# A change to a kernel

A Trainium2 kernel in Tile. Each change is traced through the code before it is run; then its result is given, and at the end why.

## The inputs

From the reference program:

~~~python
D_MODEL = 1024
BATCH = 1
SEQ = 512
DEPTH = 1
CTX_LEN = 256
GRID_W = 64
HEAD_DIM = 128
N_Q_HEADS = D_MODEL // HEAD_DIM
N_KV_HEADS = N_Q_HEADS // 4
GQA_GROUP = N_Q_HEADS // N_KV_HEADS
ROPE_AXIS_DIM = HEAD_DIM // 2
ROPE_THETA = 10000.0
Q_BLOCK = 128
CONV_DIM = D_MODEL
CONV_WIDTH = 31
PEER_HEADS = 8
PEER_N_KEYS = 128
PEER_EXPERTS = PEER_N_KEYS * PEER_N_KEYS
PEER_TOPK = 16
PEER_KEY_DIM = 256
PEER_HALF = PEER_KEY_DIM // 2
PEER_CHUNK = 128
N_MOD = 6
EPS = 1e-6
Q_W = N_Q_HEADS * HEAD_DIM
KV_W = N_KV_HEADS * HEAD_DIM
IN_SPLITS = (Q_W, Q_W + KV_W, Q_W + 2 * KV_W, Q_W + 2 * KV_W + 2 * CONV_DIM, Q_W + 2 * KV_W + 2 * CONV_DIM + D_MODEL)
IN_W = IN_SPLITS[-1] + D_MODEL
N_MIXERS = 4
HEAD_DIM_2 = 64
N_Q_HEADS_2 = D_MODEL // HEAD_DIM_2
N_KV_HEADS_2 = 4
GQA_GROUP_2 = N_Q_HEADS_2 // N_KV_HEADS_2
ATTN_Q_DIM = N_Q_HEADS_2 * HEAD_DIM_2
ATTN_KV_DIM = N_KV_HEADS_2 * HEAD_DIM_2
ATTN_IN_DIM = ATTN_Q_DIM + 2 * ATTN_KV_DIM
SWA_WINDOW = 128
def setup_inputs(seed=0):
    out = dict(first_inputs(seed))
    for name, value in second_inputs(seed + 1).items():
        if name != "x":
            out[name + "_2"] = value
    return out
def setup_inputs(seed=0):
    import zlib
    import numpy as np
    out = dict(_drawn_inputs(seed))
    spreads = {}
    factors = {'ctx': 4.949,
     'b_mod': 3.969,
     'norm1_g': 2.966,
     'q_norm_g': 8.0,
     'k_norm_g': 8.0,
     'conv_b': 8.0,
     'conv_ln_g': 3.062,
     'conv_ln_b': 8.0,
     'norm_mix_2': 5.83,
     'norm_ffn_2': 4.054,
     'swa_sinks_2': 30.808}
    for name, (base, spread) in spreads.items():
        noise = np.random.default_rng([zlib.crc32(name.encode()), seed]).standard_normal(out[name].shape)
        drawn = base * np.exp(spread * noise) if base else spread * noise
        out[name] = __import__('jax').numpy.asarray(drawn.astype(out[name].dtype))
    for name, factor in factors.items():
        out[name] = (out[name] * factor).astype(out[name].dtype)
    return out
~~~

## The kernel

This version passes the check below. Parts that the changes do not touch are left out, as marked.

~~~python
import math
from contextlib import ExitStack
import numpy as np
import concourse.bass as bass
import concourse.tile as tile
from concourse import mybir
from concourse._compat import with_exitstack
from concourse.masks import make_identity
F32 = mybir.dt.float32
F32R = mybir.dt.float32r
I32 = mybir.dt.int32
BF = mybir.dt.bfloat16
# ... lines 13 to 15 left out
AX = mybir.AxisListType
T = 512
D = 1024
NK = 8
TC = 256
NT = 4
# ... lines 22 to 33 left out
MODS = (10, 20, 30, 40)
# ... lines 35 to 42 left out
PC = {}
# ... lines 44 to 46 left out
    PC[_n] = slice(_o, _o + _w)
    _o += _w
NPC = _o
# ... lines 50 to 57 left out
class Pace:
# ... lines 59 to 64 left out
        self.eng = {"PE": nc.tensor, "V": nc.vector, "S": nc.scalar}
# ... lines 66 to 127 left out
    def fill(self, key, start):
        while True:
            qs = [q for q in self.q[key][self.inner[key]:] if q]
            for q in qs:
                if q[0][4] <= self.t[key] or (self.t[key] + q[0][0] <= start + (SLACK if q is self.q[key][0] else BULK)
                                              and self.ready(q[0][2], key) <= self.t[key] + 0.1):
                    self.pop(key, q)
                    break
            else:
                r, _, q = min(((self.ready(q[0][2], key), i, q) for i, q in enumerate(qs)), default=(math.inf, 0, ()))
                if not q or max(r, self.t[key]) + q[0][0] > start + (SLACK if q is self.q[key][0] else BULK):
                    return
                self.pop(key, q)
    def catch_up(self, key):
        for q in self.q[key]:
            while q and self.ready(q[0][2], key) <= self.t[key]:
                self.pop(key, q)
    def pop(self, key, q):
        was, self.inner[key] = self.inner[key], 1 + next(i for i, x in enumerate(self.q[key]) if x is q)
        item = q.pop(0)
        more = item[1]()
        if isinstance(more, tuple):
            q.insert(0, (more[0], item[1], self.name(more[1])) + item[3:])
        self.inner[key] = was
    def name(self, tile):
        return tile.tensor.name if hasattr(tile, "tensor") else tile
    def later(self, items, tile, tag=None, level=1, deadline=1e9, key="V"):
        self.q[key][level].extend((c, f, self.name(tile), tag, deadline) for c, f in items)
    def run(self, steps, tag=None, level=1):
        c, tile = next(steps)
        self.later([(c, lambda: next(steps, None))], tile, tag, level)
    def need(self, tag, key="V"):
        for q in self.q[key]:
            while any(x[3] == tag for x in q):
                self.pop(key, q)
    def flush(self, levels=3):
        while any(q for x in self.q.values() for q in x[:levels]):
            for key in ("PE", "V"):
                for q in self.q[key][:levels]:
                    while q:
                        self.pop(key, q)
    def ring(self, key, bufs, tile):
        r = self.rings.setdefault(key, [])
        n = tile.tensor.name
        r.append(n)
        if len(r) > bufs:
            self.done[n] = (self.used.get(r.pop(0), 0.0), None)
        return tile
    def load(self, tile):
        n = tile.tensor.name
        start = max(self.t["D"], self.ready(n, "D"))
        self.t["D"] = start + math.prod(tile.shape) * 4 / 350e3
# ... lines 180 to 186 stand in the diff
    nc = tc.nc
    pace = Pace(nc)
    V, S, PE, G = pace.engine("V"), pace.engine("S"), pace.engine("PE"), nc.gpsimd
    dbg = dbg or {}
    PSUM = bass.MemoryType.PSUM
    hand = ExitStack()
    hand.enter_context(tc.manual_schedule())
    class pool:
        def __init__(self, stack, name, bufs=1, **kw):
            self.name, self.bufs = name, bufs
            self.p = stack.enter_context(tc.tile_pool(name=name, bufs=bufs, reuse_waits="tile", **kw))
        def tile(self, shape, dt, name, tag=None, bufs=None):
            kw = {k: v for k, v in (("tag", tag), ("bufs", bufs)) if v}
            return pace.ring((self.name, tag or name), bufs or self.bufs, self.p.tile(shape, dt, name=name, **kw))
    const = pool(ctx, "const")
    stream = pool(ctx, "stream")
    sm = pool(ctx, "small", 4)
    dram = ctx.enter_context(tc.tile_pool(name="dram", bufs=1, space=bass.MemoryType.DRAM))
    slab = pool(ctx, "slab", 5)
    ps_mm = pool(ctx, "ps_mm", 2, space=PSUM)
    def sl(shape, dt, name):
        return slab.tile(shape, dt, name=name, tag="slab")
# ... lines 209 to 215 left out
    def mm_tile(n=512):
        return ps_mm.tile([128, n], F32, name="mm", tag="mm")
    def mm3(o, ah, al, bh, bl, start, stop):
        PE.matmul(o, ah, bh, start=start, stop=False)
        PE.matmul(o, ah, bl, start=False, stop=False)
        PE.matmul(o, al, bh, start=False, stop=stop)
    def split(hi, lo, src):
        S.copy(hi, src)
        V.tensor_sub(lo, src, hi.bitcast(F32))
    def wraw(src, shape, into=None):
        t = stream.tile(shape, F32, name="raw", tag="raw", bufs=3) if into is None else into
        nc.sync.dma_start(t, src)
        pace.load(t)
        return t
    def wcols(w, c0, n=256):
        return w.rearrange("(k p) c -> p k c", p=128)[:, :, c0:c0 + n]
    class Weights:
# ... lines 233 to 240 stand in the diff
            n, self.np = self.np, self.np + 1
            src = self.srcs[n]
            self.load()
            raw = self.raw[n]
            if len(src) > 2 and src[2] is None:
                self.held.append(self.raw.pop(n))
                self.ready[n] = raw
# ... lines 248 to 255 left out
            parts = [slice(k, k + m) for k in range(0, src[1][1], m)]
            def high(ks):
                return lambda: S.copy(hi[:, ks], raw[:, ks])
            def low(ks, last):
                def f():
                    V.tensor_sub(lo[:, ks], raw[:, ks], hi[:, ks].bitcast(F32))
                    if last:
                        self.raw.pop(n)
                        self.load()
# ... lines 265 to 267 left out
            later([(0.0, high(ks)) for ks in parts], raw, tag, True, due - 2)
            later([(1.1, low(ks, ks is parts[-1])) for ks in parts], hi, tag, True, due)
        def release(self, r):
            self.held = [x for x in self.held if x is not r]
            self.load()
        def ahead(self, n, us):
            while self.np < min(self.i + n, len(self.srcs)):
                self.prep(us)
        def next(self, us=5.0, keep=False, ahead=1):
            r = self.ready.pop(self.i - 1, None)
            if r is not None and not isinstance(r, tuple) and not keep:
                self.release(r)
            self.load()
            if self.np == self.i:
                self.prep(0.0)
            need(("w", id(self), self.i))
            self.i += 1
            self.ahead(ahead, us)
            return self.ready[self.i - 1]
    def cols256(w, c0):
        return (wcols(w, c0), [128, 8, 256])
    def later(items, tile, tag=None, first=False, deadline=1e9, key="V"):
        pace.later(items, tile, tag, 0 if first else 1, deadline, key)
    need = pace.need
    def rstd_of(ss, n, dim):
        sd = sm.tile([128, n], F32, name="sd", tag=f"sd{n}")
        S.activation(sd, ss, AF.Sqrt, bias=eps, scale=1.0 / dim)
# ... lines 295 to 299 left out
        S.activation(scr, x, AF.Square, accum_out=ss)
        return rstd_of(ss, 1, D)
    def block_T(w, b, hi, lo, n=T, mid=()):
        ps = mm_tile()
        for k in range(NK):
            for k_, f in mid:
                if k_ == k:
                    f()
            mm3(ps[:, :n], w[0][:, k, b * 128:b * 128 + 128], w[1][:, k, b * 128:b * 128 + 128],
                hi[:, k, 0:n], lo[:, k, 0:n], k == 0, k == NK - 1)
        pace.fill("V", pace.t["PE"])
        return ps
    def part_T(w, b, hi, lo, cols, ps=None):
        ps = mm_tile() if ps is None else ps
# ... lines 314 to 319 left out
        ps = mm_tile(256)
# ... lines 321 to 360 left out
    def row_of(dst, col, tmp, h):
        ps = mm_tile()
        for j in range(4):
            d = tmp.tile([128, 128], F32, name="diag", tag="w2", bufs=4)
            V.tensor_scalar(d, ident, col[:, 4 * h + j:4 * h + j + 1], None, op0=ALU.mult)
            PE.matmul(ps[:, j * 128:j * 128 + 128], ones, d, start=True, stop=True)
        S.copy(dst[:, h * 512:h * 512 + 512], ps)
    pcol = const.tile([128, NPC], F32, name="pcol")
    nc.scalar.dma_start(pcol, A["pcol"])
    w_mod, w_in = A["w_mod"], A["w_in"]
    x_v = A["x"].rearrange("(t p) d -> p t d", p=128)
    ctx_v = A["ctx"].rearrange("(t p) d -> p t d", p=128)
    xt = sl([128, NT, D], F32, "xt")
# ... lines 374 to 377 left out
    def ffn_pieces():
        r = []
        for f0, f1 in FH:
            for fc in range(f0 // 2, f1 // 2):
                r += [cols256(A["w_gu"], fc * 256), cols256(A["w_gu"], DFF + fc * 256) + ((lambda: up_tiles(),) if not fc else ())]
            for d in range(2):
                for kb in range(f0, f1, 4):
                    n = min(4, f1 - kb)
                    r.append((w_dn[:, kb:kb + n, d * 512:d * 512 + 512], [128, n, 512]))
        return r
    def peer_pieces():
# ... lines 389 to 391 left out
        for s, j in enumerate(DSEQ):
            r += fresh(s + 1) + [(pv[:, 2 * j:2 * j + 2, :], [128, 2, D])]
            if s in MODS:
                r.append(mod_w(20 + MODS.index(s)))
        return r
    def mod_w(c):
        return (wcols(w_mod, c * 256), [128, 8, 256], None)
    wp = Weights([cols256(w_in, c) for c in (2560, 1536, 1024, 2816, 1792, 1280, 0, 3072, 2048, 256)]
                 + [x for c in range(4) for x in (cols256(w_in, 3584 + c * 256), mod_w(8 + c))
                    + tuple(cols256(w_in, x) for x in {1: (512,), 2: (3328, 2304), 3: (768,)}.get(c, ()))]
                 + [x for c in range(4) for x in (cols256(w_in, 4608 + c * 256), mod_w(12 + 2 * c), mod_w(13 + 2 * c))]
# ... lines 403 to 412 left out
                    for c in range(2) for d in range(2)]
                 + ffn_pieces())
    ident = const.tile([128, 128], F32, name="ident")
    make_identity(nc, ident)
    ones = const.tile([128, 128], F32, name="ones")
# ... lines 418 to 435 stand in the diff
    with ExitStack() as mx:
        wk = pool(mx, "mixwk", 2)
        px = ExitStack()
# ... lines 439 to 460 stand in the diff
                V.tensor_tensor(mod1[:, js, :], pcs[c][:, c_ // 4, :, :],
                                pcol[:, j0 + 2 * c_:j0 + 2 * c_ + 2, None].to_broadcast([128, 2, 2]), op=ALU.add)
# ... lines 463 to 508 stand in the diff
        for k in range(NK):
            ps = ps_tr.tile([128, T], F32, name="tr", tag="tr")
# ... lines 511 to 518 stand in the diff
        nc.scalar.dma_start(ct_, ctx_v)
        def scaled(y, src, sc, sh, use_act):
            if use_act:
                S.activation(y, src, AF.Identity, scale=sc, bias=sh)
            else:
                V.tensor_scalar(y, src, sc, sh, op0=ALU.mult, op1=ALU.add)
        def hx_blocks(c):
            for k in (2 * c, 2 * c + 1):
# ... lines 527 to 546 stand in the diff
        for t in range(2):
            r = rms_rows(ct_[:, t, :], w2([128, D], BF, "scr"))
            V.tensor_scalar(ct_[:, t, :], ct_[:, t, :], r, None, op0=ALU.mult)
        cacc_ = []
        GB = 4
        ng = [0, 0]
        def tap_list(j, g):
            def first():
                if not cacc_:
                    cacc_.append(sl([128, NK, T], F32, "cacc"))
                V.tensor_scalar(cacc_[0][:, j, :], g[:, 0:T], dw[:, j, 0:1], pcol[:, PC["cb"]][:, j:j + 1],
                                op0=ALU.mult, op1=ALU.add)
            def other(t):
                def f():
                    acc = cacc_[0][:, j, :]
                    V.scalar_tensor_tensor(acc, g[:, t:t + T], dw[:, j, t:t + 1], acc, op0=ALU.mult, op1=ALU.add)
# ... lines 563 to 580 stand in the diff
                g = wk.tile([128, T + 2 * PAD], F32, name="g", tag="g", bufs=GB)
                G.memset(g[:, 0:PAD], 0.0)
                G.memset(g[:, PAD + T:], 0.0)
                V.scalar_tensor_tensor(g[:, PAD:PAD + T], sig[b], 1.0, ps, op0=ALU.add, op1=ALU.mult)
                lists.append(tap_list(2 * jj + b, g))
            later([x for p in zip(*lists) for x in p], g)
        ropes = {}
        def rope_tables(nm):
            ct = kq[:, 2560:3072].rearrange("p (t d) -> p t d", t=NT)
            st = kq[:, 3072:3584].rearrange("p (t d) -> p t d", t=NT)
            nc.scalar.dma_start(ct, A["rcos"])
            nc.scalar.dma_start(st, A["rsin"])
            g = w2([128, 128], F32, "rg")
            nc.scalar.dma_start(g, row(nm + "g"))
            V.tensor_tensor(ct, ct, g[:, None, :].to_broadcast([128, NT, 128]), op=ALU.mult)
            gv = g.rearrange("p (a b c) -> p a b c", a=2, b=2)
            for t in range(NT):
# ... lines 598 to 601 left out
        def head_list(nat, n, use):
            ss = sm.tile([128, n], F32, name="hss", tag=f"hss{n}")
            sq = [w2([128, 4, 128], F32, "hsq") for i in range(0, n, 4)]
# ... lines 605 to 608 left out
            def sums():
                for i in range(0, n, 4):
                    V.tensor_reduce(ss[:, i:i + 4], sq[i // 4], axis=AX.X, op=ALU.add)
                sd = sm.tile([128, n], F32, name="sd", tag=f"sd{n}")
                S.activation(sd, ss, AF.Sqrt, bias=eps, scale=1.0 / 128)
                box.append(sd)
# ... lines 615 to 619 left out
        def rope_list(nat, nm, rq=None):
            n3 = nat.rearrange("p t (h d) -> p (t h) d", d=128)
            ct, st = ropes[nm]
            def use(r):
                if rq is None:
                    V.tensor_tensor(n3, n3, r[:, :, None].to_broadcast([128, 8, 128]), op=ALU.mult)
                else:
                    V.tensor_scalar(rq, r, SCALE, None, op0=ALU.mult)
            def rot(h):
                def f():
                    nv = nat[:, :, h * 128:h * 128 + 128]
                    n5 = nv.rearrange("p t (a b c) -> p t a b c", a=2, b=2)
                    s5 = st.rearrange("p t (a b c) -> p t a b c", a=2, b=2)
                    tmp = w2([128, NT, 2, 2, 32], F32, "rtmp")
                    for b in range(2):
                        V.tensor_tensor(tmp[:, :, :, b, :], n5[:, :, :, 1 - b, :], s5[:, :, :, b, :], op=ALU.mult)
                    V.tensor_tensor(nv, nv, ct, op=ALU.mult)
                    V.tensor_tensor(nv, nv, tmp.rearrange("p t a b c -> p t (a b c)"), op=ALU.add)
                return f
            return head_list(n3, 8, use) + [(2.0, rot(0)), (2.0, rot(1))]
        kT_hi = kv.tile([128, 2, T + TC], F32R, name="kT_hi")
        kT_lo = kv.tile([128, 2, T + TC], F32R, name="kT_lo")
        v_hi = kv.tile([128, 6, 256], F32R, name="v_hi")
# ... lines 643 to 650 stand in the diff
                PE.transpose(ps[:, t * 128:t * 128 + 128], ct_[:, t, k * 128:k * 128 + 128], ident)
# ... lines 652 to 661 stand in the diff
        kc = kk[:, 4:6, :].rearrange("p t (h d) -> p (t h) d", d=128)
        def ctx_keys(r):
            kg = w2([128, 128], F32, "rg")
            nc.scalar.dma_start(kg, row("kg"))
            V.tensor_tensor(kc, kc, r[:, :, None].to_broadcast([128, 4, 128]), op=ALU.mult)
            V.tensor_tensor(kc, kc, kg[:, None, :].to_broadcast([128, 4, 128]), op=ALU.mult)
        later(rope_list(kk[:, 0:4, :], "k") + head_list(kc, 4, ctx_keys), kq, "k", True)
        w = wp.next()
        for t in range(6):
            split(v_hi[:, t, :], v_lo[:, t, :], kv_rows(w, t))
        need("k")
        rope_tables("q")
        rq = rt.tile([128, 4, 8], F32, name="rq")
        def keys_T(h, a, b):
            ps = ps_tr.tile([128, 512], F32, name="tr", tag="tr")
            for t in range(a, b):
                PE.transpose(ps[:, (t - a) * 128:(t - a) * 128 + 128], kk[:, t, h * 128:h * 128 + 128], ident)
            split(kT_hi[:, h, a * 128:b * 128], kT_lo[:, h, a * 128:b * 128], ps[:, :(b - a) * 128])
        qcs, qTs = {}, {}
        def queries(c):
            w = wp.next()
            qc = kq[:, (0 if c % 2 else 1536):(1024 if c % 2 else 2560)].rearrange("p (t d) -> p t d", t=NT)
            for t in range(NT):
                S.copy(qc[:, t, :], block_N(w, t, hx_hi, hx_lo))
            later(rope_list(qc, "q", rq[:, c, :]), kq, f"q{c}", True)
            qcs[c] = qc
        def transposed(h):
            need(f"q{h // 2}")
            qc = qcs[h // 2]
            ps = mm_tile()
            for t in range(NT):
                PE.transpose(ps[:, t * 128:t * 128 + 128], qc[:, t, h % 2 * 128:h % 2 * 128 + 128], ident)
            qT_hi = wk.tile([128, T], F32R, name="qT_hi", tag="qT", bufs=4)
            qT_lo = wk.tile([128, T], F32R, name="qT_lo", tag="qT", bufs=4)
# ... lines 696 to 698 left out
        conv_in(2, mid=lambda i: [(4, lambda: keys_T(i // 2, *((0, 4), (4, 6))[i % 2]))])
        o = sl([128, NK, T], F32, "o")
        def scores(h, t2):
# ... lines 702 to 704 left out
            for tt in range(2):
                t = 2 * t2 + tt
                qh, ql = qT_hi[:, t * 128:t * 128 + 128], qT_lo[:, t * 128:t * 128 + 128]
                own, con = (slice(0, 512), slice(512, 768)) if tt == 0 else (slice(256, 768), slice(0, 256))
                mm3(sp[:, tt, own], qh, ql, kT_hi[:, kvh, 0:512], kT_lo[:, kvh, 0:512], True, True)
                mm3(sp[:, tt, con], qh, ql, kT_hi[:, kvh, 512:768], kT_lo[:, kvh, 512:768], True, True)
            return sp
        def softmax_max(h, t2, sp):
            rs_ = rq[:, h // 2, :].rearrange("p (t h) -> p t h", h=2)[:, 2 * t2:2 * t2 + 2, h % 2]
            mx_ = sm.tile([128, 2], F32, name="mx2")
            V.tensor_reduce(mx_, sp, axis=AX.X, op=ALU.max)
# ... lines 716 to 718 left out
        def softmax_exp(tt, soft, sp, rs_, nmx):
            if not tt:
                soft += [[], sm.tile([128, 2], F32, name="den2")]
            p = wk.tile([128, 768], F32, name="p", tag="p", bufs=2)
            S.activation(p, sp[:, tt, :], AF.Exp, bias=nmx[:, tt:tt + 1], scale=rs_[:, tt:tt + 1],
                         accum_out=soft[1][:, tt:tt + 1])
            soft[0].append(p)
# ... lines 726 to 730 left out
        def probs_T(ps_, pt, tt, k3):
            pp = ps_p.tile([128, 3, 128], F32, name="pp", tag="pp")
            for k in range(3):
                kc_ = (3 * k3 + k + 2 * tt) % 6 * 128
                PE.transpose(pp[:, k, :], ps_[tt][:, kc_:kc_ + 128], ident)
            ks, qs = slice(k3 * 3, k3 * 3 + 3), slice(tt * 128, tt * 128 + 128)
            split(pt[:, 0, ks, qs], pt[:, 1, ks, qs], pp)
        def values(h, pt):
            kvh = h // 4
            po = mm_tile(256)
            for k in range(6):
                mm3(po, v_hi[:, k, kvh * 128:kvh * 128 + 128], v_lo[:, k, kvh * 128:kvh * 128 + 128],
                    pt[:, 0, k, :], pt[:, 1, k, :], k == 0, k == 5)
            return po
        transposed(0)
        px.close()
        ps_s = pool(mx, "ps_s", 1, space=PSUM)
        ps_p = pool(mx, "ps_p", 3, space=PSUM)
# ... lines 749 to 753 left out
        transposed(1)
        gw = wp.next()
        pend = None
        nmod = [0]
        def mod_done(ps):
# ... lines 759 to 787 stand in the diff
            if i + 1 < 16:
                nxt = softmax_max(*divmod(i + 1, 2), scores(*divmod(i + 1, 2)))
            if pend:
                ph, pi = pend[0], (i - 1) % 2
# ... lines 792 to 811 stand in the diff
            nc.scalar.dma_start(dst[:, 2 * c + i % 2, :], sg)
            pend = (h, pt)
            if t2 == 1:
                if h == 1:
                    queries(2)
                if h == 2:
                    conv_in(3)
# ... lines 819 to 827 stand in the diff
            split(o_hi[:, k, :], o_lo[:, k, :], o[:, k, :])
        pace.flush()
        cacc = cacc_[0]
        tap("cacc", cacc)
    with ExitStack() as mx:
        wk = pool(mx, "outwk", 2)
        ps_tr = pool(mx, "ps_tr2", 2, space=PSUM)
        ps_ln = pool(mx, "ps_ln", 1, space=PSUM)
        def w2(shape, dt=F32, name="w2"):
            return wk.tile(shape, dt, name=name, tag="w2", bufs=4)
        def wo_tiles():
            return (wk.tile([128, 8, 256], F32R, name="wo_hi", bufs=1), wk.tile([128, 8, 256], F32R, name="wo_lo", bufs=1))
        gb = wk.tile([128, D], F32, name="gb", bufs=1)
        m = wk.tile([128, NK, T], F32, name="m", bufs=1)
        def gate_in(src, j):
            t = w2([128, T], F32, "gin")
            nc.scalar.dma_start(t, src[:, j, :])
            return t
        rs = wk.tile([128, T], F32, name="lnrs", bufs=1)
        sc_ = {}
        def ln_mean():
            mean = ps_ln.tile([128, T], F32, name="mean")
            for j in range(NK):
                PE.matmul(mean, ones, cacc[:, j, :], start=j == 0, stop=j == NK - 1)
# ... lines 852 to 854 left out
        def ln_squares(j):
            sqs[j] = w2([128, T], F32, "sq")
            S.activation(sqs[j], cacc[:, j, :], AF.Square)
        def ln_var(j):
            if j == 0:
                sc_["var"] = ps_ln.tile([128, T], F32, name="var")
            PE.matmul(sc_["var"], ones, sqs.pop(j), start=j == 0, stop=j == NK - 1)
# ... lines 862 to 866 left out
        def ln_out(js):
            if "hi" not in sc_:
                sc_["hi"] = sl([128, NK, T], F32R, "sc_hi")
                sc_["lo"] = sl([128, NK, T], F32R, "sc_lo")
            for j in js:
                V.tensor_tensor(cacc[:, j, :], cacc[:, j, :], rs, op=ALU.mult)
                S.activation(cacc[:, j, :], cacc[:, j, :], AF.Silu, scale=pcol[:, PC["lg"]][:, j:j + 1],
                             bias=pcol[:, PC["lb"]][:, j:j + 1])
# ... lines 875 to 877 left out
        V.scalar_tensor_tensor(a2, mod2[:, 16:24], 1.0, pcol[:, PC["n2"]], op0=ALU.add, op1=ALU.mult)
        for c in range(4):
            w = wp.next()
# ... lines 881 to 922 left out
        def ty():
            return wk.tile([128, NK, 128], F32, name="ty", tag="ty", bufs=2)
        def tr():
            return ps_tr.tile([128, 4, 128], F32, name="tr", tag="tr")
# ... lines 927 to 930 left out
        for t in range(NT):
# ... lines 932 to 938 left out
            scale, rest = tile_norm(x1[:, t, :], t, hx2_hi, hx2_lo, a2, mod2[:, 8:16],
                                    wk.tile([128, D], F32, name="macc", bufs=1), rms)
# ... lines 941 to 952 left out
    gp = pool(hp_, "gp")
    hg = gp.tile([128, D], F32, name="hg")
    yg = gp.tile([128, D], F32, name="yg")
    g2b = gp.tile([128, D], F32, name="g2b")
# ... lines 957 to 970 left out
        def f():
            if tab == "peer_u":
                V.scalar_tensor_tensor(r, r, 1.0, hg, op0=ALU.mult, op1=ALU.mult, accum_out=dots[:, j:j + 1])
                if j % 16 == 15:
                    sl_ = slice(j - 15, j + 1)
                    S.activation(cf[:, sl_], dots[:, sl_], AF.Gelu)
                    V.tensor_tensor(cf[:, sl_], cf[:, sl_], wg[:, sl_], op=ALU.mult)
            elif j == 0:
                V.tensor_scalar(yg, r, cf[:, j:j + 1], None, op0=ALU.mult)
            else:
                V.scalar_tensor_tensor(yg, r, cf[:, j:j + 1], yg, op0=ALU.mult, op1=ALU.add)
            free.append(slot)
# ... lines 983 to 994 left out
    def stage_a(b, p, mid=lambda: None):
# ... lines 996 to 998 left out
        ps = mm_tile(TD)
# ... lines 1000 to 1006 left out
    us, dn = {}, None
    ro = ExitStack()
    if True:
# ... lines 1010 to 1048 left out
        for h in range(8):
            w, pss = early if h == 0 else (wp.next(), None)
# ... lines 1051 to 1069 left out
        def route(t):
# ... lines 1071 to 1075 left out
            c1 = cand[:, :, 0:64].rearrange("p h (a b) -> p h a b", a=4)
# ... lines 1077 to 1152 left out
                def f():
                    for u4 in range(2):
                        pw = ps_r.tile([128, 4, 128], F32, name="r", tag="r")
                        for u in range(4):
                            v = 4 * u4 + u
                            PE.matmul(pw[:, u, :], oa[:, v // 2, :, v % 2], ob[:, v // 2, :, v % 2], start=True, stop=True)
                        n = 2 * (t * (128 // GW) + g)
                        o = 8 * g8 + 4 * u4
                        for i in range(2):
                            st = wst[i]
                            S.copy(st[:, :, o:o + 4], pw[:, :, i * 64:i * 64 + 64].rearrange("p t i -> p i t"))
                            if o == GW - 4:
                                nc.scalar.dma_start(wr_d[n // 2][:, i * 64 * GW:(i + 1) * 64 * GW],
                                                    st.rearrange("p i t -> p (i t)"))
# ... lines 1167 to 1194 left out
        def lead(b):
            nc.scalar.dma_start(g_d[b], stage_a(b, gp, between))
# ... lines 1197 to 1201 left out
    with ExitStack() as de:
        dn = pool(de, "dn", 2)
        ps_y = pool(de, "ps_y", 1, space=PSUM)
        ys = [[ps_y.tile([128, 512], F32, name=f"y{t}{h}") for h in range(2)] for t in range(NTD)]
        wr, wfs = {}, {}
        def load_wr(c):
            if c not in wr:
                wr[c] = dn.tile([128, NGRP, CH * GW], F32, name="wr", tag="wr", bufs=2)
                nc.sync.dma_start(wr[c], wr_d[:, :, c * CH * GW:(c + 1) * CH * GW].rearrange("g p c -> p g c"))
                pace.load(wr[c])
        def load_g(b):
            gts[b] = dn.tile([128, TD], F32, name="gt", tag="gt", bufs=GTB)
            nc.sync.dma_start(gts[b], g_d[b])
            pace.load(gts[b])
        def stage_w(b):
            c, i = divmod(b, CH)
            gt, w = gts.pop(b), wr[c]
            wf = dn.tile([128, 2, TD], F32R, name="wf", tag="wf", bufs=4)
            wfs[b] = wf
            def mult():
                V.tensor_tensor(gt.rearrange("p (g t) -> p g t", t=GW), gt.rearrange("p (g t) -> p g t", t=GW),
                                w[:, :, i * GW:(i + 1) * GW], op=ALU.mult)
                S.copy(wf[:, 0, :], gt)
# ... lines 1225 to 1227 left out
            later([(0.46, mult)], gt, ("wf", b), True, due)
            later([(0.46, low)], wf, ("wf", b), True, due + 1)
        def stage_y(b, v, ts, first, last):
            vh, vl = v
            wf = wfs[b]
            for t in ts:
                wh, wl = wf[:, 0, t * 128:t * 128 + 128], wf[:, 1, t * 128:t * 128 + 128]
                for x, y in ((wh, vh), (wh, vl), (wl, vh)):
                    for h in range(2):
                        PE.matmul(ys[t][h], x, y[:, b % 2, h * 512:h * 512 + 512],
                                  start=first and x is wh and y is vh, stop=last and x is wl)
            pace.fill("V", pace.t["PE"])
        steps = len(DSEQ)
        def wv_tiles():
            t = sl([128, 2, 8, 256], F32R, "wv")
            return t[:, 0], t[:, 1]
        def prepare(s):
            if s >= steps:
                return
            j = DSEQ[s]
            for b in (2 * j, 2 * j + 1):
# ... lines 1249 to 1271 stand in the diff
        def fin_a(t):
            y = dn.tile([128, D], F32, name="yt", tag="wr" if t in (1, 2) else "yt", bufs=2)
            rms = Rms()
            for h in range(2):
                hs = slice(h * 512, h * 512 + 512)
                yield 1.3, xs
                V.tensor_tensor(y[:, hs], ys[t][h] if t < NTD else yg[:, hs], g2b[:, hs], op=ALU.mult)
# ... lines 1279 to 1281 left out
        def fin_b(t):
# ... lines 1283 to 1285 left out
            for h in range(2):
                hs = slice(h * 512, h * 512 + 512)
# ... lines 1288 to 1298 left out
                pass
        def fin_c(t):
            sq[t][0]()
        def fin_r(t):
            banks = [mm_tile() if t == NT - 1 else ys[t][h] for h in range(2)]
# ... lines 1304 to 1310 stand in the diff
        nlead = nfetch[0]
        for b in (2 * DSEQ[0], 2 * DSEQ[0] + 1):
            if b >= LEAD:
                gts[b] = stage_a(b, dn)
            stage_w(b)
        prepare(1)
        for s, j in enumerate(DSEQ[:-2]):
            if s + 1 < steps:
                for b in (2 * DSEQ[s + 1], 2 * DSEQ[s + 1] + 1):
                    if b >= LEAD:
# ... lines 1321 to 1328 stand in the diff
                pace.load(xs)
            if s == steps - 5:
                while nfetch[0] < len(fetches):
                    gather(len(fetches))
                    need("row")
                need("row")
                nc.sync.dma_start(fng, row("fng"))
                pace.load(fng)
                h_hi = sl([128, NK, T], F32R, "h_hi")
                h_lo = sl([128, NK, T], F32R, "h_lo")
                pace.run(fin_3(), "fin")
            if s == steps - 3:
                need("fin")
                fin_r(3)
            gather(min(nfetch[0] + 4, nlead + (s + 1) * (256 - nlead) // (steps - 6)))
            for b in (2 * j, 2 * j + 1):
                need(("wf", b))
# ... lines 1346 to 1356 stand in the diff
            for b, v in last4:
                need(("wf", b))
                stage_y(b, v, (t,), False, b == last4[-1][0])
        tile_y(0)
        run(fin_a(0))
# ... lines 1362 to 1370 left out
        wv, wk_ = wp.next(), None
        kv = sl([128, 4, 1024], F32R, "kv")
        k_hi, k_lo = (kv[:, i, :].rearrange("p (b t) -> p b t", b=2) for i in range(2))
        v_hi, v_lo = (kv[:, 2 + i, :].rearrange("p (t c) -> p t c", t=NT) for i in range(2))
        def values_of(t):
            split(v_hi[:, t, :], v_lo[:, t, :], block_N(wv, t, h_hi, h_lo))
        def keys_of(b, half):
            cs = slice(half * 256, half * 256 + 256)
            ps = part_T(wk_, b, h_hi, h_lo, cs)
            split(k_hi[:, b, cs], k_lo[:, b, cs], ps[:, cs])
# ... lines 1381 to 1384 left out
        wk_ = wp.next()
# ... lines 1386 to 1399 left out
    with ExitStack() as sw:
        wk = pool(sw, "swk", 2)
        ps_tr = pool(sw, "ps_tr2", 2, space=PSUM)
        pss = ExitStack()
        ps_s = pool(pss, "ps_s2", 2, space=PSUM)
        sink = wk.tile([128, 16], F32, name="sink", bufs=1)
        nc.scalar.dma_start(sink, row("sink"))
        nds = {}
        def load_bias(c):
            nds[c] = wk.tile([128, 8, 256], F32, name="nd", tag="nd", bufs=1)
# ... lines 1410 to 1469 left out
        def probs_T(p, nk):
            pt = wk.tile([128, 2, 2, 512], F32R, name="pt", tag="pt", bufs=2)
            for kt in range(nk):
                pp = ps_tr.tile([128, 512], F32, name="tr", tag="tr")
# ... lines 1474 to 1500 left out
                    fill_["ps"] = mm_tile()
# ... lines 1502 to 1518 left out
        for i, st in enumerate(steps):
# ... lines 1520 to 1523 left out
            pt = probs_T(*probs)
# ... lines 1525 to 1536 left out
        def tr():
            return ps_tr.tile([128, 512], F32, name="tr", tag="tr").rearrange("p (k t) -> p k t", k=4)
# ... lines 1539 to 1549 left out
        gw, uw = wp.next(), wp.next()
# ... lines 1551 to 1554 left out
        prev(wk.tile([128, NK, 128], F32, name="ty", tag="pt", bufs=2), tr)
    with ExitStack() as ff:
        wk = pool(ff, "fwk", 2)
# ... lines 1558 to 1560 left out
        for f0, f1 in FH:
            f_hi = wk.tile([128, 12, T], F32R, name="f_hi", tag="f_hi", bufs=1)
            f_lo = wk.tile([128, 12, T], F32R, name="f_lo", tag="f_lo", bufs=1)
            for fc in range(f0 // 2, f1 // 2):
                sg = []
                gw = wp.next() if fc else gw
# ... lines 1567 to 1589 left out
            for d in range(2):
# ... lines 1591 to 1599 left out
                if end:
                    wa, wb = wp.next(), wp.next()
                    for t in range(NT):
# ... lines 1603 to 1610 left out
                        for c in range(2):
                            cs = slice(c * 512, c * 512 + 512)
# ... lines 1613 to 1670 left out
~~~

## The check

Each version is built for the chip and then run in the instruction-level simulator with its race detector on. The run must end, and the outputs must be finite and agree with the reference within bounds. A version can fail by a data race, a semaphore race, a deadlock, NaN or inf, wrong values, a read of memory that it has not written, or a refusal by the build. The simulator fills memory that was never written with NaN and refuses most reads of bytes that still belong to an earlier tile. Tile gives a tile its slot at its first write; tiles of one tag take their slots in the order in which the code first writes them, while other ready work may be reordered; a deadlock over slots is found when the kernel is built.

## Change 1, to the kernel above

~~~diff
--- before.py
+++ after.py
@@ -180,7 +180,6 @@
         self.done[n] = (self.t["D"] + 2.0, "D")
 MID = (0, 1, 3, 4)
 MIDE = (2, 4)
-HM = 5
 US = 8
 @with_exitstack
 def tile_dit_peer_then_swa_block(ctx, tc, A, out, dbg=None):
@@ -233,8 +232,9 @@
         def __init__(self, srcs):
             self.srcs, self.raw, self.ready, self.held = srcs, {}, {}, []
             self.nl = self.np = self.i = 0
+            self.most = 3
         def load(self):
-            while self.nl < len(self.srcs) and len(self.raw) + len(self.held) < 3:
+            while self.nl < len(self.srcs) and len(self.raw) + len(self.held) < self.most:
                 self.raw[self.nl] = wraw(*self.srcs[self.nl][:2])
                 self.nl += 1
         def prep(self, us):
@@ -418,18 +418,21 @@
     V.memset(ones, 1.0)
     eps = const.tile([128, 1], F32, name="eps")
     V.memset(eps, EPS)
-    cc = const.tile([128, 8, 2], F32, name="cc")
-    S.activation(cc.rearrange("p a b -> p (a b)"), pcol[:, PC["c"]], AF.Silu)
+    cc = const.tile([128, 46], F32, name="cc")
+    V.memset(cc[:, 16:46], 0.0)
+    S.activation(cc[:, 0:16], pcol[:, PC["c"]], AF.Silu)
+    quad = const.tile([128, 32], F32, name="quad")
+    V.tensor_reduce(quad, ident.rearrange("p (g i) -> p i g", g=4), axis=AX.X, op=ALU.add)
     mod1 = const.tile([128, 16, 2], F32, name="mod1")
     a1 = const.tile([128, 8, 2], F32, name="a1")
     mod2 = const.tile([128, 24], F32, name="mod2")
     a2 = const.tile([128, 8], F32, name="a2")
     V.tensor_scalar(pcol[:, PC["dw"]], pcol[:, PC["dw"]], 0.5, None, op0=ALU.mult)
     dw = pcol[:, PC["dw"]].rearrange("p (k t) -> p k t", t=TAPS)
-    def mod_chunk(ps, j, w, n):
-        for i in range(2):
-            for k in range(8):
-                PE.matmul(ps[:, j + i, :], w[:, k, i * 128:i * 128 + 128], cc[:, k, 0:n], start=k == 0, stop=k == 7)
+    def mod_rows(ps, w):
+        for k in range(8):
+            g = slice(k % 4 * 32, k % 4 * 32 + 32)
+            PE.matmul(ps[g, :], cc[:, 2 * k:2 * k + 32], w[:, k, :], start=k < 4, stop=k >= 4)
     x1_d = dram.tile([128, NT, D], F32, name="x1_d")
     sga_d = dram.tile([128, NK, T], F32, name="sga_d")
     sgc_d = dram.tile([128, NK, T], F32, name="sgc_d")
@@ -439,22 +442,25 @@
         ps_tr = pool(px, "ps_tr", 3, space=PSUM)
         rt = pool(mx, "rope")
         m1 = ExitStack()
-        mw = pool(m1, "modw", 3)
+        mw = pool(m1, "modw", 2)
         modx = sl([128, 2, 8, 256], F32, "modx")
         mraw = {}
-        for c, into in ((0, 0), (4, 0), (None, 0), (3, 1), (7, 1), (1, 0), (5, 1), (2, modx[:, 0]), (6, modx[:, 1])):
-            if c is None:
-                for t in range(NT):
-                    nc.sync.dma_start(xt[:, t, :], x_v[:, t, :])
-                continue
-            if into == 1:
-                into = mw.tile([128, 8, 256], F32, name="mw", tag="mw")
-            mraw[c] = wraw(*mod_w(c)[:2], **({} if isinstance(into, int) else {"into": into}))
+        for t in range(NT):
+            nc.sync.dma_start(xt[:, t, :], x_v[:, t, :])
+        def first_loads(pieces):
+            for c, into in pieces:
+                if c is None:
+                    wp.most = into
+                    wp.load()
+                else:
+                    mraw[c] = wraw(*mod_w(c)[:2], **({} if into is None else {"into": into()}))
+        def mw_tile():
+            return mw.tile([128, 8, 256], F32, name="mw", tag="mw")
+        first_loads(((0, None), (4, None), (None, 1), (1, mw_tile), (5, mw_tile)))
         def w2(shape, dt=F32, name="w2"):
             return wk.tile(shape, dt, name=name, tag="w2", bufs=4)
         pcs = {}
         j0 = PC["bmod"].start
-        msc = wk.tile([128, 2, 6, 256], F32, name="msc", tag="pt", bufs=1)
         def mod_scale(c):
             for c_ in (c, c + 4):
                 js = slice(2 * c_, 2 * c_ + 2)
@@ -463,46 +469,21 @@
             V.scalar_tensor_tensor(a1[:, 2 * c:2 * c + 2, :], mod1[:, 8 + 2 * c:10 + 2 * c, :], 1.0,
                                    pcol[:, PC["n1"]][:, 2 * c:2 * c + 2, None].to_broadcast([128, 2, 2]),
                                    op0=ALU.add, op1=ALU.mult)
+        ps_x = pool(px, "ps_x", 1, space=PSUM)
         def mod_pair(c):
-            pcs[c] = ps_mm.tile([128, 2, 2, 2], F32, name="pc", tag="mm")
-            pss = {}
-            for c_ in (c, c + 4):
-                pss[c_] = ps_tr.tile([2, 256], F32, name="tr", tag="tr")
-                for k in range(8):
-                    PE.matmul(pss[c_], cc[:, k, :], mraw[c_][:, k, :], start=k == 0, stop=k == 7)
-                mr = msc[0:2, 1, c + 3 * (c_ > 3), :]
-                if c:
-                    S.copy(mr, pss[c_])
-                else:
-                    V.tensor_copy(mr, pss[c_])
-            for c_ in (c, c + 4):
-                mr = msc[0:2, 1, c + 3 * (c_ > 3), :]
+            ps = ps_x.tile([128, 2, 256], F32, name="mr", tag="mr")
+            for i in range(2):
+                mod_rows(ps[:, i, :], mraw[c + 4 * i])
+            mr = w2([128, 2, 256], F32, "mrow")
+            S.copy(mr, ps)
+            pcs[c] = ps_tr.tile([128, 2, 2, 2], F32, name="pc", tag="tr")
+            for i in range(2):
                 for j in range(2):
-                    PE.transpose(pcs[c][:, c_ // 4, j, :], mr[:, j * 128:j * 128 + 128], ident[:2, :2])
-        msums = {}
-        def mod_sums(c_):
-            a = msc[:, 0, (0 if c_ < 4 else 2):(2 if c_ < 4 else 4), :]
-            for i in range(2):
-                V.tensor_scalar(a[:, i, :], mraw[c_][:, 0, :], cc[:, 0, i:i + 1], None, op0=ALU.mult)
-            for k in range(1, 8):
-                for i in range(2):
-                    V.scalar_tensor_tensor(a[:, i, :], mraw[c_][:, k, :], cc[:, k, i:i + 1], a[:, i, :],
-                                           op0=ALU.mult, op1=ALU.add)
-            msums[c_] = a
-        def mod_sums_done(c):
-            pcs[c] = ps_mm.tile([128, 2, 2, 2], F32, name="pc", tag="mm")
-            for c_ in (c, c + 4):
-                a = msums.pop(c_)
-                for j in range(2):
-                    for i in range(2):
-                        PE.matmul(pcs[c][:, c_ // 4, j, i:i + 1], a[:, i, j * 128:j * 128 + 128], ones[:, 0:1],
-                                  start=True, stop=True)
+                    PE.matmul(pcs[c][:, i, j, :], mr[:, i, j * 128:j * 128 + 128], quad[:, 0:2], start=True, stop=True)
         xnT = sl([128, NK, T], F32, "xnT")
         ss = sm.tile([128, NT], F32, name="ss4", bufs=1)
         for t in range(NT):
             S.activation(w2([128, D], BF, "scr"), xt[:, t, :], AF.Square, accum_out=ss[:, t:t + 1])
-        mod_pair(0)
-        wp.load()
         r4 = rstd_of(ss, NT, D)
         for t in range(NT):
             V.tensor_scalar(xt[:, t, :], xt[:, t, :], r4[:, t:t + 1], None, op0=ALU.mult)
@@ -511,8 +492,6 @@
             for t in range(NT):
                 PE.transpose(ps[:, t * 128:t * 128 + 128], xt[:, t, k * 128:k * 128 + 128], ident)
             S.copy(xnT[:, k, :], ps)
-            if k == 3:
-                mod_sums(3)
         hx_hi = sl([128, NK, T], F32R, "hx_hi")
         hx_lo = sl([128, NK, T], F32R, "hx_lo")
         ct_ = sl([128, 2, D], F32, "ct_")
@@ -527,20 +506,23 @@
                 y = w2([128, T], F32, "ny")
                 scaled(y, xnT[:, k, :], a1[:, k, 0:1], mod1[:, k, 0:1], True)
                 split(hx_hi[:, k, :], hx_lo[:, k, :], y)
-        mod_scale(0)
-        mod_sums(7)
-        hx_blocks(0)
-        mod_pair(1)
-        mod_scale(1)
+        mod_pair(0)
+        first_loads(((None, 2), (2, lambda: wk.tile([128, 12, 256], F32, name="mw2", tag="pt", bufs=1)[:, 0:8, :]),
+                     (6, lambda: modx[:, 0]), (3, lambda: modx[:, 1]), (7, None)))
+        wconv = [wp.next(ahead=0), wp.next(ahead=0)]
+        pconv = [mm_tile(), mm_tile(), ps_x.tile([128, T], F32, name="c0"), ps_x.tile([128, T], F32, name="c1")]
+        for c in range(4):
+            if c:
+                mod_pair(c)
+            mod_scale(c)
+            hx_blocks(c)
+            for i, ps in enumerate(pconv):
+                w, b = wconv[i // 2], i % 2
+                for k in (2 * c, 2 * c + 1):
+                    mm3(ps, w[0][:, k, b * 128:b * 128 + 128], w[1][:, k, b * 128:b * 128 + 128],
+                        hx_hi[:, k, :], hx_lo[:, k, :], k == 0, k == NK - 1)
+        wp.most = 3
         wp.load()
-        hx_blocks(1)
-        mod_pair(2)
-        mod_sums_done(3)
-        wconv = wp.next(ahead=0)
-        mod_scale(2)
-        hx_blocks(2)
-        mod_scale(3)
-        hx_blocks(3)
         wp.ahead(1, 5.0)
         m1.close()
         kv = pool(mx, "kv")
@@ -563,18 +545,18 @@
                     ng[1] += t == TAPS - 1
                 return f
             return [(0.7, first)] + [(0.67, other(t)) for t in range(1, TAPS)]
-        def conv_in(jj, w=None, mid=lambda i: ()):
-            w = w or wp.next()
+        def conv_in(jj, given=None, mid=lambda i: ()):
+            w = None if given else wp.next()
             sig = []
             for b in range(2):
-                ps = block_T(w, b, hx_hi, hx_lo, mid=mid(b))
+                ps = given[b] if given else block_T(w, b, hx_hi, hx_lo, mid=mid(b))
                 sg = w2([128, T], F32, "sg")
                 S.activation(sg, ps, AF.Tanh, scale=0.5)
                 sig.append(sg)
-            w = wp.next()
+            w = None if given else wp.next()
             lists = []
             for b in range(2):
-                ps = block_T(w, b, hx_hi, hx_lo, mid=mid(2 + b))
+                ps = given[2 + b] if given else block_T(w, b, hx_hi, hx_lo, mid=mid(2 + b))
                 while ng[0] - ng[1] >= GB:
                     pace.pop("V", pace.q["V"][1])
                 ng[0] += 1
@@ -643,8 +625,13 @@
         v_lo = kv.tile([128, 6, 256], F32R, name="v_lo")
         def kv_rows(w, t):
             return block_N(w, t, hx_hi, hx_lo) if t < 4 else block_N(w, t - 4, hc[:, 0], hc[:, 1])
-        conv_in(0, wconv)
+        conv_in(0, pconv)
         hc = sl([128, 2, NK, TC], F32R, "hc")
+        kq = sl([128, 4096], F32, "kq")
+        kk = kq[:, 0:1536].rearrange("p (t d) -> p t d", t=6)
+        w = wp.next()
+        for t in range(4):
+            S.copy(kk[:, t, :], kv_rows(w, t))
         for k in range(NK):
             ps = ps_tr.tile([128, TC], F32, name="tr", tag="tr")
             for t in range(2):
@@ -652,10 +639,7 @@
             y = w2([128, TC], F32, "ny")
             scaled(y, ps, a1[:, k, 1:2], mod1[:, k, 1:2], k % 2 == 0)
             split(hc[:, 0, k, :], hc[:, 1, k, :], y)
-        kq = sl([128, 4096], F32, "kq")
-        kk = kq[:, 0:1536].rearrange("p (t d) -> p t d", t=6)
-        w = wp.next()
-        for t in range(6):
+        for t in range(4, 6):
             S.copy(kk[:, t, :], kv_rows(w, t))
         rope_tables("k")
         conv_in(1)
@@ -759,29 +743,17 @@
             j = nmod[0]
             nmod[0] += 2
             V.tensor_tensor(mod2[:, j:j + 2], ps, pcol[:, j0 + 16 + j:j0 + 18 + j], op=ALU.add)
-        msum = []
-        def mod_sum(w):
-            a = w2([128, 256], F32, "ma")
-            def item(k):
-                def f():
-                    if k:
-                        V.scalar_tensor_tensor(a, w[:, k, :], cc[:, k, 0:1], a, op0=ALU.mult, op1=ALU.add)
-                    else:
-                        V.tensor_scalar(a, w[:, 0, :], cc[:, 0, 0:1], None, op0=ALU.mult)
-                    if k == 7:
-                        wp.release(w)
-                return f
-            later([(0.4, item(k)) for k in range(8)], w, "mod", True)
-            msum.append((a, w))
-        def mod_sum_done():
-            if msum:
-                a, w = msum.pop(0)
-                if any(x is w for x in wp.held):
-                    need("mod")
+        def mod_more(w):
+            ps = mm_tile(256)
+            mod_rows(ps, w)
+            mr = w2([128, 256], F32, "mrow")
+            S.copy(mr, ps)
+            def f():
                 ps = mm_tile(2)
-                for i in range(2):
-                    PE.matmul(ps[:, i:i + 1], a[:, i * 128:i * 128 + 128], ones[:, 0:1], start=True, stop=True)
+                for j in range(2):
+                    PE.matmul(ps[:, j:j + 1], mr[:, j * 128:j * 128 + 128], quad[:, 0:1], start=True, stop=True)
                 mod_done(ps)
+            return f
         for i in range(16):
             h, t2 = divmod(i, 2)
             softmax_scale(*soft)
@@ -792,20 +764,15 @@
                 S.copy(o[:, ph, pi * 256:pi * 256 + 256], values(*pend))
             if t2 == 0 and 1 <= h < 7:
                 transposed(h + 1)
+            more = []
             if t2 or h >= 4:
-                if h < HM:
-                    ps = mm_tile(2)
-                    mod_chunk(ps[:, :, None], 0, wp.next(US), 1)
-                    mod_done(ps)
-                else:
-                    mod_sum_done()
-                    mod_sum(wp.next(US, t2 == 1))
+                more = [(6, mod_more(wp.next(US)))]
             pt = wk.tile([128, 2, 6, 256], F32R, name="pt", tag="pt", bufs=1)
             ps_, soft = soft[0], []
             mid = [(k, lambda n=n: probs_T(ps_, pt, n // 2, n % 2)) for n, k in enumerate(MID)]
             if i + 1 < 16:
                 mid += [(k, lambda tt=tt: softmax_exp(tt, soft, *nxt)) for tt, k in enumerate(MIDE)]
-            ps = block_T(gw, i % 2, hx_hi, hx_lo, mid=mid)
+            ps = block_T(gw, i % 2, hx_hi, hx_lo, mid=mid + more)
             dst, c = (sga_d, sgc_d)[i // 8], i // 2 % 4
             sg = w2([128, T], F32, "sg")
             S.activation(sg, ps, AF.Tanh, scale=0.5)
@@ -819,9 +786,8 @@
                 if h == 3:
                     queries(3)
                 if h < 7:
-                    gw = wp.next(US, h >= HM)
+                    gw = wp.next(US)
         S.copy(o[:, 7, 256:512], values(*pend))
-        mod_sum_done()
         o_hi = sl([128, NK, T], F32R, "o_hi")
         o_lo = sl([128, NK, T], F32R, "o_lo")
         for k in range(NK):
@@ -1249,23 +1215,19 @@
                 load_wr(b // CH)
                 if b < LEAD:
                     load_g(b)
-        def mod_add(c, w):
-            a = dn.tile([128, 256], F32, name="ma", bufs=1)
-            cs = slice(c * 256, c * 256 + 256)
-            def item(k):
-                def f():
-                    if k:
-                        V.scalar_tensor_tensor(a, w[:, k, :], cc[:, k, 0:1], a, op0=ALU.mult, op1=ALU.add)
-                    else:
-                        V.tensor_scalar(a, w[:, 0, :], cc[:, 0, 0:1], None, op0=ALU.mult)
-                    if k == 7:
-                        wp.release(w)
-                return f
-            def whole():
-                ps = mm_tile(256)
-                PE.matmul(ps, ones, a, start=True, stop=True)
-                V.tensor_tensor(g2b[:, cs], g2b[:, cs], ps, op=ALU.add)
-            later([(0.4, item(k)) for k in range(8)] + [(0.4, whole)], w, "mod", True)
+        quads = gp.tile([128, 128], F32, name="quads")
+        V.tensor_copy(quads, quad[:, 0:1].to_broadcast([128, 128]))
+        mrow = []
+        def mod_rows_of(w):
+            ps = mm_tile(256)
+            mod_rows(ps, w)
+            mr = dn.tile([128, 256], F32, name="mr", bufs=1)
+            S.copy(mr, ps)
+            mrow.append(mr)
+        def mod_add(c):
+            ps = mm_tile(256)
+            PE.matmul(ps, quads, mrow.pop(), start=True, stop=True)
+            V.tensor_tensor(g2b[:, c * 256:c * 256 + 256], g2b[:, c * 256:c * 256 + 256], ps, op=ALU.add)
         fng = hg
         nm = pcol[:, PC["nm"]]
         sq = {}
@@ -1304,7 +1266,6 @@
             sq.pop(t)[1](dn.tile([128, NK, 128], F32, name="ty", tag="ty", bufs=1),
                          lambda: banks.pop(0).rearrange("p (k t) -> p k t", k=4))
         nc.scalar.dma_start(g2b, row("bg2"))
-        kept = False
         prepare(0)
         for b in range(LEAD - REST, LEAD):
             lead(b)
@@ -1321,8 +1282,7 @@
                         gts[b] = stage_a(b, dn)
                     stage_w(b)
                 prepare(s + 2)
-            v = wp.next(keep=kept)
-            kept = False
+            v = wp.next()
             if s == steps // 2:
                 xs = sl([128, NT, D], F32, "x1")
                 nc.sync.dma_start(xs, x1_d)
@@ -1346,11 +1306,12 @@
                 stage_y(b, v, range(NTD), s == 0 and b % 2 == 0, False)
                 del wfs[b]
             if s in MODS:
-                mod_add(MODS.index(s), wp.next())
-                kept = True
+                mod_rows_of(wp.next())
+            if s - 1 in MODS:
+                mod_add(MODS.index(s - 1))
         for b in (2 * DSEQ[-1], 2 * DSEQ[-1] + 1):
             stage_w(b)
-        va = wp.next(keep=kept)
+        va = wp.next()
         vb = wp.next()
         last4 = [(2 * j + i, v) for j, v in zip(DSEQ[-2:], (va, vb)) for i in range(2)]
         def tile_y(t):
~~~

### Trace

1. Hunks in diff order.
   - `HM` goes.
   - `Weights.most` replaces the constant 3 in `load`.
   - `cc` becomes [128,46] with a zero tail; `quad` [128,32] is new; `mod_rows` replaces `mod_chunk`.
   - `modw` drops to 2 bufs, the load order changes, and `msc` goes.
   - PSUM pool `ps_x` is new (tags `mr`, `c0`, `c1`); `mod_pair` is rewritten; `mod_sums` goes.
   - The first conv block is accumulated per `hx_blocks(c)` into four open banks `pconv`.
   - `conv_in` takes given PSUM tiles.
   - `kq` and four `kv_rows` copies move ahead of the `hc` loop.
   - `mod_more` replaces `mod_sum`; `mod_rows_of`/`mod_add`, with `quads` and `mr`, replace the vector sums in the expert loop; `keep` arguments go.

2. `cc` and `mod_rows`. `cc[:, 2*k:2*k+32]` at k=7 is columns 14 to 45, inside 46; columns 16 to 45 are written by `V.memset(cc[:, 16:46], 0.0)`, 0 to 15 by the Silu. Rows 0 and 1 of each 32-row result are the two wanted products; the other 30 rows are finite by-products. For k=0..3, `start=k < 4` opens quadrants 0, 32, 64, 96; k=4..7 add to the same four. The Trainium skill's PSUM page says `first_mm` clears per bank and 32-partition quadrant, so each start clears only its own quadrant. In `mod_pair` the second half (i=1) shares the bank, but the i=0 sums are finished by then, and only bits are cleared. Sound.

3. `quad`. `ident.rearrange("p (g i) -> p i g", g=4)` reduced over g gives quad[p,i]=1 where p%32==i. A matmul of `mr` with `quad[:, 0:2]` sums rows i, 32+i, 64+i, 96+i, which is the sum over all eight k. The output [128,2] lands in `pcs[c][:, i, j, :]`, and `mod_scale` reads `pcs[c][:, c_ // 4, :, :]`; i equals c_//4. Values agree.

4. PSUM banks before `px.close()`: `mm` 2, `tr` 3, `mr` 1, `c0` 1, `c1` 1, total 8. Could the four open groups clear each other? Each has its own bank, and `mod_pair` between them uses `mr` and `tr` only. Start is at k==0 and stop at k==7, each once. `pconv[0:2]` come from columns 2560 and `pconv[2:4]` from 1536, which is the order `conv_in` consumed them. No fault.

5. Raw slots (3). mod 0 takes slot 0, mod 4 slot 1, and with `most`=1 piece 0 takes slot 2. After `mod_pair(0)` has read both, `most`=2 loads piece 1 into slot 0 and mod 7 goes into slot 1. The first `wp.next(ahead=0)` pops raw 0 and loads piece 2 into slot 2; the second loads piece 3 into slot 0. After the loop `most=3` loads piece 4 into slot 1, released by `mod_pair(3)`. No circle: each reuse follows a reader already emitted. `mw2` is 12*256*4 = 12288 bytes, equal to the `pt` tile, and columns 0:8 are written by the DMA before `mod_pair(2)` reads them.

6. Slab slots: `slab = pool(ctx, "slab", 5)`. First writes run: `xt`, `xnT`, `ct_` (DMA), `modx` (second `first_loads`), `hx_hi`, `hx_lo`. The sixth takes the slot of `xt`, whose last reads are the transposes into `xnT`. After `hx_blocks(3)`, `xnT` and `modx` are dead. Live: `ct_`, `hx_hi`, `hx_lo`; two slots are free.

7. Next comes `conv_in(0, pconv)`, which queues tap lists; the first tap runs `cacc_.append(sl([128, NK, T], F32, "cacc"))` and writes it. `cacc` is then live to the end of the mixer. Then `hc = sl(...)` is called without a write, `kq = sl(...)`, and `S.copy(kk[:, t, :], kv_rows(w, t))` for t=0..3 gives `kq` its slot. Only afterwards does the loop over k write `hc` by `split(hc[:, 0, k, :], ...)`, while `PE.transpose(... ct_[:, t, k * 128 ...])` still reads `ct_` up to k=7.

8. Count at the first write of `hc`: `ct_`, `hx_hi`, `hx_lo`, `kq`, and `cacc` if a tap has been emitted. That is five held and `hc` is the sixth. In the earlier order `kq` was first written after the `ct_` reads ended, so the peak was `ct_`, `hx_hi`, `hx_lo`, `cacc`, `hc` = 5. The new order adds one.

9. Does a tap get emitted before the `hc` loop? Taps sit at level 1 of the V queue and are ready once `g` is written. `block_T` ends with `pace.fill("V", pace.t["PE"])`, which pops them while V is modelled as behind PE. The body of `block_N` is left out, as are the engine wrappers, so the fill inside it is not printed. Its four calls advance PE by several microseconds, during which V has little other than weight splits, and hiding taps under such blocks is what the queue is for. If no tap popped there, the count would be exactly 5 and the build would go through.

10. Can the wait resolve if `cacc` is present? `hc` at k=0 needs a release. `hx_hi`, `hx_lo` and `cacc` are read far later; `kq` is read by ropes and queries; `ct_` is released only after the k=7 transposes. Those need `tr` slots (3 bufs): `tr` of k=1 is drained by `V.tensor_scalar` in `scaled` (k odd), which stands on the V queue behind `V.tensor_sub(lo, ...)` of k=0, which reads the `hc` bytes that have no slot. The transpose for k=4 needs that `tr` slot. The S queue also stands at `S.copy(hi, src)`. The circle is closed: `hc` waits for `ct_`, and `ct_` waits for work behind `hc`. The kernel enters `tc.manual_schedule()`, which keeps the written order on each engine, so nothing overtakes.

11. `mod_more`: `mod_rows` reads `w` before the next `wp.next` releases it. `f` runs at k=6 of `block_T`: its `mm_tile(2)` takes the slot drained by `S.copy(mr, ps)`, and `mr` is read after that copy. `nmod` still advances by 2 in call order. No fault seen.

12. Expert loop: `mod_rows_of` at s in MODS fills `mr`; `mod_add` at s+1 pops it. `quads` is `quad[:, 0:1]` broadcast to [128,128], so every output row carries the row-0 sum, as the all-ones matmul did. `mr` has one buffer and its read precedes the next write by nine steps. The raw tile is released by the following `wp.next()`, after its matmuls are emitted. Sound.

13. Weighing: the modulation arithmetic, banks and raw slots hold. The slab count is the one place over budget: six tiles for five slots once a tap has been emitted. The remaining doubt is the unprinted `block_N` fill. The forecast is a slot deadlock over `hc`, found when the kernel is built.

Verdict before the run: it deadlocks (chance of passing: 31 in 100).

### Result

The version deadlocked.

~~~text
DeadlockException: Deadlock detected!
Tile g_1415 (needed by I-1416, InstMemset from kernel.py::564) is waiting for a slot of tag 'g' (without tag= or offset=, a tile's tag is its name) of pool 'mixwk' (bufs=4); all of that tag's slots are held by g_498, g_505, g_879, g_914.
Tile raw_803 (needed by I-804, InstDMACopy from kernel.py::226) is waiting for a slot of tag 'raw' (without tag= or offset=, a tile's tag is its name) of pool 'stream' (bufs=3); all of that tag's slots are held by raw_463, raw_502, raw_544.
Tile hc_509 (needed by I-638, InstTensorCopy from kernel.py::75) is waiting for a slot of tag 'slab' of pool 'slab' (bufs=5); all of that tag's slots are held by cacc_540, ct__197, hx_hi_195, hx_lo_196, kq_510.
Tile tr_666 (needed by I-667, InstMatmult from kernel.py::75) is waiting for a slot of tag 'tr' (without tag= or offset=, a tile's tag is its name) of pool 'ps_tr' (bufs=3); all of that tag's slots are held by tr_642, tr_650, tr_658.
If the tiles on a line above must be live at the same time, raise bufs= for their tag or give some of them another tag.
  line 1628, in kernel: with tile.TileContext(nc) as tc:
~~~

## Trying a fix

Steps 8 to 10 found this: `hc_509` waits, and its line lists `cacc_540`, `ct__197`, `hx_hi_195`, `hx_lo_196`, `kq_510`, so a tap did run. The repair must end `ct_` before `kq` starts; writing `kq` after the `hc` loop needs no sixth slot.

~~~diff
--- before.py
+++ after.py
@@ -628,9 +628,4 @@
         conv_in(0, pconv)
         hc = sl([128, 2, NK, TC], F32R, "hc")
-        kq = sl([128, 4096], F32, "kq")
-        kk = kq[:, 0:1536].rearrange("p (t d) -> p t d", t=6)
-        w = wp.next()
-        for t in range(4):
-            S.copy(kk[:, t, :], kv_rows(w, t))
         for k in range(NK):
             ps = ps_tr.tile([128, TC], F32, name="tr", tag="tr")
@@ -640,5 +635,8 @@
             scaled(y, ps, a1[:, k, 1:2], mod1[:, k, 1:2], k % 2 == 0)
             split(hc[:, 0, k, :], hc[:, 1, k, :], y)
-        for t in range(4, 6):
+        kq = sl([128, 4096], F32, "kq")
+        kk = kq[:, 0:1536].rearrange("p (t d) -> p t d", t=6)
+        w = wp.next()
+        for t in range(6):
             S.copy(kk[:, t, :], kv_rows(w, t))
         rope_tables("k")
~~~

At the first write of `hc` at most `ct_`, `hx_hi`, `hx_lo` and `cacc` hold slots, so `hc` is the fifth; `kq` then takes the slot of `ct_`. The waits for `tr`, `raw` and `g` should go with the circle. The order of weight pieces is unchanged and no tile is added. A later fault in the new modulation code could have been hidden, but none shows in the printed lines. Chance of passing: 85 in 100.

The patched version passed the check.

The run confirms the slot count and the rest of the change for the check; the patched version was not run on a chip. The patch cures the fault and gives up one part: the four `kv_rows` blocks ahead of the `hc` loop. The try's "must end `ct_` before `kq` starts" is too strong: holding back the taps that first write `cacc` until the `hc` loop has read `ct_` out would also keep the count at five.

## Why change 1 failed

A tile takes its slot at its first write and keeps it until its last access, so a tag's tiles live at one point may not exceed `bufs` when the freeing read stands behind the waiting write. That a tile takes its slot at its first write comes from the check's terms, and the five slots from `slab = pool(ctx, "slab", 5)`. Before the change, program order protected these lines: `kq` was first written after the `hc` loop had read `ct_` out.

On a chip. The build stops while the instructions are being ordered, so no program exists and nothing reaches a chip.

The trace in hindsight. Steps 7, 8 and 10 decided it, and they hold. Step 9 rested on the left-out body of `block_N` and left open whether a tap had run; the message settles it, since `cacc` holds a slot. Its last sentence is not assured: a tap popped inside the `hc` loop, before `ct_` was read out, would also have made `cacc` a sixth tile. Step 13 called the slab count the one place over budget, and the patched version's pass agrees: with `kq` moved back, nothing else in the change failed the check.

To carry over. When a change moves the first write of a tile ahead of the last reads of another tile of the same tag, list every tile of that tag live at that point against `bufs`, and check whether the reads that would free a slot depend, directly or through the slots of another tag, on work that stands behind the waiting write on an in-order queue.
